# Transformer block: chunked relative-position attention, gated short convolution, squared-ReLU MLP

A Trainium2 kernel in Tile, and a series of changes to it. Each change is traced through the code, then its result is given.

The kernel splits each fp32 operand of its large products into high and low parts and sums partial products on TensorE, with `hT` holding the input times `norm1_g`, transposed; the row scale of the norm is applied after the products. `qkv_stages` projects eight pairs of heads, and `weave` interleaves the attention of one pair (`main`) with the projection of the next (`fill`), with `later` and `step` delaying chosen work. `pin` chains every matmul and transpose in code order, and `gate` places an instruction after the newest pinned one. During attention PSUM holds two `mm`, three `tp`, one two-bank `s` and one `av` slot. Most gate tiles, convolution, merge and MLP follow through `t_layout` and `t_stages`, with partial results parked in DRAM tiles.

## The reference

~~~python
import jax, jax.numpy as jnp
from jax import lax
import numpy as np
D_MODEL = 1024
BATCH = 1
SEQ = 1024
DEPTH = 1
CHUNK = 64
N_PREV_CHUNKS = 8
BAND_CHUNKS = N_PREV_CHUNKS + 1
N_HEADS = 16
HEAD_DIM = 64
D_ATTN = N_HEADS * HEAD_DIM
D_CONV = D_MODEL
CONV_WIDTH = 3
MAX_REL = 256
D_FF = 4 * D_MODEL
N_BRANCHES = 2
EPS = 1e-6
NEG_INF = -1e30
kernel_name = "chunk_causal_hybrid_attn_shortconv_block"
def rms_norm(x, g):
    xf = x.astype(jnp.float32)
    y = xf * lax.rsqrt(jnp.mean(xf * xf, axis=-1, keepdims=True) + EPS)
    return (y * g.astype(jnp.float32)).astype(x.dtype)
def chunk_band(t):
    b, nc, c, h, dh = t.shape
    tp = jnp.pad(t, ((0, 0), (N_PREV_CHUNKS, 0), (0, 0), (0, 0), (0, 0)))
    band = jnp.stack([tp[:, o:o + nc] for o in range(BAND_CHUNKS)], axis=2)
    return band.reshape(b, nc, BAND_CHUNKS * c, h, dh)
def chunked_relpos_attention(q, k, v, q_norm_g, k_norm_g, rel_bias):
    b, s, _ = q.shape
    nc = s // CHUNK
    kw = BAND_CHUNKS * CHUNK
    q = rms_norm(q.reshape(b, nc, CHUNK, N_HEADS, HEAD_DIM), q_norm_g)
    k = rms_norm(k.reshape(b, nc, CHUNK, N_HEADS, HEAD_DIM), k_norm_g)
    v = v.reshape(b, nc, CHUNK, N_HEADS, HEAD_DIM)
    kb = chunk_band(k)
    vb = chunk_band(v)
    q_idx = jnp.arange(CHUNK)[:, None]
    k_idx = jnp.arange(kw)[None, :]
    dist = q_idx - k_idx + N_PREV_CHUNKS * CHUNK
    rel_idx = jnp.clip(dist, -MAX_REL, MAX_REL) + MAX_REL
    bias = rel_bias[:, rel_idx].astype(jnp.float32)
    key_chunk = jnp.arange(nc)[:, None] + (jnp.arange(kw) // CHUNK)[None, :] - N_PREV_CHUNKS
    valid = key_chunk >= 0
    scale = HEAD_DIM ** -0.5
    scores = jnp.einsum('bnqhd,bnkhd->bnhqk', q, kb).astype(jnp.float32) * scale
    scores = scores + bias[None, None]
    scores = jnp.where(valid[None, :, None, None, :], scores, NEG_INF)
    probs = jax.nn.softmax(scores, axis=-1).astype(vb.dtype)
    out = jnp.einsum('bnhqk,bnkhd->bnqhd', probs, vb)
    return out.reshape(b, s, D_ATTN)
def gated_short_conv(bg, cg, xc, conv_w, conv_b):
    s = xc.shape[1]
    u = cg * xc
    up = jnp.pad(u, ((0, 0), (CONV_WIDTH - 1, 0), (0, 0)))
    conv = conv_b + sum(conv_w[j] * up[:, j:j + s] for j in range(CONV_WIDTH))
    return bg * conv
def setup_inputs(seed: int = 0) -> dict:
    key = jax.random.key(seed)
    ks = jax.random.split(key, 20)
    f32 = jnp.float32
    d_in = 3 * D_ATTN + 3 * D_CONV
    return {
        "x": jax.random.normal(ks[0], (BATCH, SEQ, D_MODEL), f32),
        "norm1_g": 1.0 + 0.05 * jax.random.normal(ks[1], (D_MODEL,), f32),
        "w_in": jax.random.normal(ks[2], (D_MODEL, d_in), f32) * D_MODEL ** -0.5,
        "q_norm_g": 1.0 + 0.05 * jax.random.normal(ks[3], (HEAD_DIM,), f32),
        "k_norm_g": 1.0 + 0.05 * jax.random.normal(ks[4], (HEAD_DIM,), f32),
        "rel_bias": 0.5 * jax.random.normal(ks[5], (N_HEADS, 2 * MAX_REL + 1), f32),
        "conv_w": jax.random.normal(ks[6], (CONV_WIDTH, D_CONV), f32) * CONV_WIDTH ** -0.5,
        "conv_b": 0.02 * jax.random.normal(ks[7], (D_CONV,), f32),
        "w_attn_proj": jax.random.normal(ks[8], (D_ATTN, D_MODEL), f32) * D_ATTN ** -0.5,
        "w_conv_proj": jax.random.normal(ks[9], (D_CONV, D_MODEL), f32) * D_CONV ** -0.5,
        "w_gate": jax.random.normal(ks[10], (D_MODEL, N_BRANCHES * D_MODEL), f32) * D_MODEL ** -0.5,
        "b_gate": 0.02 * jax.random.normal(ks[11], (N_BRANCHES * D_MODEL,), f32),
        "w_out": jax.random.normal(ks[12], (D_MODEL, D_MODEL), f32) * D_MODEL ** -0.5,
        "norm2_g": 1.0 + 0.05 * jax.random.normal(ks[13], (D_MODEL,), f32),
        "w_up": jax.random.normal(ks[14], (D_MODEL, D_FF), f32) * D_MODEL ** -0.5,
        "w_down": jax.random.normal(ks[15], (D_FF, D_MODEL), f32) * D_FF ** -0.5,
    }
def reference(x, norm1_g, w_in, q_norm_g, k_norm_g, rel_bias, conv_w, conv_b,
              w_attn_proj, w_conv_proj, w_gate, b_gate, w_out, norm2_g, w_up, w_down):
    for _ in range(DEPTH):
        h = rms_norm(x, norm1_g)
        proj = jnp.einsum('bsd,de->bse', h, w_in)
        q, k, v, bg, cg, xc = jnp.split(
            proj,
            [D_ATTN, 2 * D_ATTN, 3 * D_ATTN,
             3 * D_ATTN + D_CONV, 3 * D_ATTN + 2 * D_CONV],
            axis=-1)
        y_attn = chunked_relpos_attention(q, k, v, q_norm_g, k_norm_g, rel_bias)
        y_conv = gated_short_conv(bg, cg, xc, conv_w, conv_b)
        y_attn = jnp.einsum('bse,ed->bsd', y_attn, w_attn_proj)
        y_conv = jnp.einsum('bse,ed->bsd', y_conv, w_conv_proj)
        gates = jax.nn.sigmoid(jnp.einsum('bsd,de->bse', h, w_gate) + b_gate)
        g_attn, g_conv = jnp.split(gates, 2, axis=-1)
        merged = g_attn * y_attn + g_conv * y_conv
        x = x + jnp.einsum('bsd,de->bse', merged, w_out)
        h2 = rms_norm(x, norm2_g)
        u = jnp.square(jax.nn.relu(jnp.einsum('bsd,df->bsf', h2, w_up)))
        x = x + jnp.einsum('bsf,fd->bsd', u, w_down)
    return x
_drawn_inputs = setup_inputs
def setup_inputs(seed=0):
    import zlib
    import numpy as np
    out = dict(_drawn_inputs(seed))
    spreads = {}
    factors = {'q_norm_g': 8.0, 'k_norm_g': 8.0, 'conv_b': 5.523, 'b_gate': 8.0}
    for name, (base, spread) in spreads.items():
        noise = np.random.default_rng([zlib.crc32(name.encode()), seed]).standard_normal(out[name].shape)
        drawn = base * np.exp(spread * noise) if base else spread * noise
        out[name] = __import__('jax').numpy.asarray(drawn.astype(out[name].dtype))
    for name, factor in factors.items():
        out[name] = (out[name] * factor).astype(out[name].dtype)
    return out
~~~

## The kernel

This version passes the check below.

~~~python
from contextlib import ExitStack
import concourse.bass as bass
import concourse.tile as tile
from concourse import mybir
from concourse._compat import with_exitstack
from concourse.masks import make_identity
F32 = mybir.dt.float32
F32R = mybir.dt.float32r
AF = mybir.ActivationFunctionType
ALU = mybir.AluOpType
AX = mybir.AxisListType
PSUM = bass.MemoryType.PSUM
DRAM = bass.MemoryType.DRAM
P = 128
S = 1024
D = 1024
NH = 16
DH = 64
FF = 4096
NT = S // P
ND = D // P
HC = 512
EPS = 1e-6
NEG = -1e30
C_BG = 0
C_CW = 16
C_CB = 40
C_GQ = 48
C_GK = 49
C_G1 = 50
C_G2 = 58
NSV = 66
@with_exitstack
def block_kernel(ctx, tc, x, xt, wqkv, wcnv, wgate, wcp, wap, wout, wup, wdown,
                 biasw, svec, out):
    nc = tc.nc
    const = ctx.enter_context(tc.tile_pool(name="const", bufs=1))
    apool = ctx.enter_context(tc.tile_pool(name="apool", bufs=2))
    dram = ctx.enter_context(tc.tile_pool(name="dram", bufs=1, space=DRAM))
    psmm = ctx.enter_context(tc.tile_pool(name="psmm", bufs=2, space=PSUM))
    sv = const.tile([P, NSV], F32, name="sv")
    nc.sync.dma_start(sv[:], svec)
    ident = const.tile([P, P], F32, name="ident")
    make_identity(nc, ident)
    ones = const.tile([P, P], F32, name="ones")
    nc.gpsimd.memset(ones[:], 1.0)
    nhalf = const.tile([P, 4], F32, name="nhalf")
    nc.gpsimd.memset(nhalf[:], -0.5)
    gq8 = const.tile([P, 1], F32, name="gq8")
    nc.vector.tensor_scalar(gq8[:], sv[:, C_GQ:C_GQ + 1], DH ** -0.5, None, op0=ALU.mult)
    last = [None]
    def pin(ins):
        if last[0] is not None:
            tc.add_manual_dep(ins.ins, last[0].ins.name, mybir.DependencyInfo(
                mybir.DependencyClass.NoSync, mybir.DependencyReason.DATA), reason="order")
        last[0] = ins
    def matmul(ps, lhsT, rhs, start, stop):
        pin(nc.tensor.matmul(ps, lhsT, rhs, start=start, stop=stop))
    def transpose(o, i):
        pin(nc.tensor.transpose(o, i, ident[:]))
    def split(hi, lo, src, eng=None):
        return (nc.scalar.copy(hi, src),
                (eng or nc.vector).tensor_tensor(lo, src, hi.bitcast(F32), op=ALU.subtract))
    def gate(ins):
        tc.add_manual_dep(ins.ins, last[0].ins.name, mybir.DependencyInfo(
            mybir.DependencyClass.NoSync, mybir.DependencyReason.DATA), reason="order")
        return ins
    def fetch_w(src, shape, name, pool=None):
        raw = (pool or wp[0]).tile([P] + shape, F32, name=f"r_{name}", tag="raw",
                                   bufs=4 if pool else wp[2])
        nc.sync.dma_start(raw[:], src)
        return raw
    def split_w(raw, name, gated=False, eng=None):
        w = wp[0].tile([P, 2] + list(raw.shape[1:]), F32R, name=f"w_{name}", tag="w", bufs=wp[1])
        ins = split(w[:, 0], w[:, 1], raw[:], eng)
        if gated:
            for i in ins:
                gate(i)
        return w
    def load_w(src, shape, name):
        return split_w(fetch_w(src, shape, name), name)
    def load_t(src, name):
        return [load_w(src[u], [4, P], f"{name}_{u}") for u in range(2)]
    def rstd(y, t, v):
        nc.gpsimd.tensor_tensor(y, v, nhalf[:, :v.shape[1]], op=ALU.pow)
        nc.gpsimd.tensor_tensor(t, y, y, op=ALU.mult)
        nc.gpsimd.tensor_tensor(t, t, v, op=ALU.mult)
    turn = [0]
    banks = [(psmm, "mm")] * 2
    def bank(name):
        pool, tag = banks[turn[0] % len(banks)]
        turn[0] += 1
        return pool.tile([P, HC], F32, name=name, tag=tag)
    def t_stages(src, mov, evac, name, order=None):
        st = {}
        def load():
            st["w"] = load_t(src, name)
        def mm(c, kt):
            def go():
                if kt == 0:
                    st[c] = bank(f"ps_{name}_{c}")
                w = st["w"][kt // 4]
                for n, (i, j) in enumerate(((0, 0), (1, 0), (0, 1))):
                    matmul(st[c][:], w[:, i, kt % 4, :], mov[c][:, j, kt, :],
                           kt == 0 and n == 0, kt == ND - 1 and n == 2)
                if kt == ND - 1:
                    evac(c, st[c])
            return go
        return load, [[mm(c, kt) for kt in range(ND)] for c in range(2)]
    def t_layout(*a):
        load, halves = t_stages(*a)
        load()
        for h in halves:
            for f in h:
                f()
    def new_act(name):
        return [apool.tile([P, 2, ND, HC], F32R, name=f"{name}{c}", tag="act") for c in range(2)]
    hT = new_act("hT")
    rr = const.tile([P, 2, NT], F32, name="rr")
    rb = const.tile([P, S], F32, name="rb")
    att = ExitStack()
    a1 = att.enter_context(tc.tile_pool(name="a1", bufs=2))
    wp = (a1, 6, 2)
    attp = ExitStack()
    pst = attp.enter_context(tc.tile_pool(name="pst", bufs=3, space=PSUM))
    pss = attp.enter_context(tc.tile_pool(name="pss", bufs=1, space=PSUM))
    psv = attp.enter_context(tc.tile_pool(name="psv", bufs=1, space=PSUM))
    aoD = [[dram.tile([2, P, HC], F32, name=f"aoD{p}_{c}") for c in range(2)]
           for p in range(NH // 2)]
    gD = [dram.tile([P, S], F32, name=f"gD{t}") for t in range(16)]
    mcD = [dram.tile([P, S], F32, name=f"mcD{t}") for t in range(ND)]
    def row_tile(pool, st):
        xg = pool.tile([P, ND, P], F32, name=f"xt{st}", tag="xt", bufs=3)
        nc.sync.dma_start(xg[:], xt[st])
        nc.vector.tensor_tensor(xg[:], xg[:],
                                sv[:, C_G1:C_G1 + ND].unsqueeze(2).to_broadcast([P, ND, P]),
                                op=ALU.mult)
        so = (st % 4) * P
        h = hT[st // 4]
        split(h[:, 0, :, so:so + P], h[:, 1, :, so:so + P], xg[:])
    def row_scale(pool, sts):
        n, a = len(sts), sts[0]
        w = pool.tile([P, 4, 4], F32, name=f"rw{a}", tag="rw")
        ss, v, y, t = (w[:, i, :n] for i in range(4))
        for st in sts:
            xn = pool.tile([P, D], F32, name=f"xn{st}", tag="xn")
            nc.sync.dma_start(xn[:], x[st * P:(st + 1) * P, :])
            nc.scalar.activation(xn[:], xn[:], AF.Square, accum_out=w[:, 0, st - a:st - a + 1])
        nc.gpsimd.tensor_scalar(v, ss, 1.0 / D, EPS, op0=ALU.mult, op1=ALU.add)
        nc.gpsimd.tensor_scalar(rr[:, 1, a:a + n], v, EPS, None, op0=ALU.mult)
        rstd(y, t, v)
        nc.gpsimd.tensor_scalar(t, t, -0.5, 1.5, op0=ALU.mult, op1=ALU.add)
        nc.gpsimd.tensor_tensor(rr[:, 0, a:a + n], y, t, op=ALU.mult)
    PA = [slice(0, DH), slice(DH, P)]
    class Pair:
        pass
    def qkv_stages(p):
        c = Pair()
        c.ao = [None] * 2
        c.q2, c.k2, c.kk, c.qn = [None] * 2, [None] * 2, [None] * 2, [None] * 2
        c.raw, c.ws = [None] * 4, [None] * 4
        def fetch(u, pool=None):
            c.raw[u] = fetch_w(wqkv[p, u], [2, 384], f"q{p}_{u}", pool)
        def cut(u, gated=True):
            c.ws[u] = split_w(c.raw[u], f"q{p}_{u}", gated)
        def mm(st, dt):
            hf, s4 = st // 4, st % 4
            def go():
                if st == 0 and dt == 0:
                    c.vt = a1.tile([P, NT, 2, 2, DH], F32R, name=f"vt{p}", tag="vt")
                if s4 == 0 and dt == 0:
                    c.qn[hf] = a1.tile([P, 4, 2, P], F32, name=f"qn{p}_{hf}", tag="qn")
                if dt == 0:
                    c.ps = bank(f"psq{p}_{st}")
                def mms(kt, ps, first, end):
                    for i, j in ps:
                        matmul(c.ps[:, :384], hT[hf][:, i, kt, s4 * P:(s4 + 1) * P],
                               c.ws[kt // 2][:, j, kt % 2, :], first and (i, j) == (0, 0),
                               end and (i, j) == (1, 0))
                if p == 0 and st == 0:
                    mms(dt, ((0, 0), (0, 1)), dt == 0, False)
                    if dt == ND - 1:
                        for kt in range(ND):
                            mms(kt, ((1, 0),), False, kt == ND - 1)
                else:
                    mms(dt, ((0, 0), (0, 1), (1, 0)), dt == 0, dt == ND - 1)
                if dt == ND - 1:
                    evac(st, c.ps)
            return go
        def evac(st, ps):
            hf, s4 = st // 4, st % 4
            qk = ps[:, 0:256].rearrange("p (a b) -> p a b", a=4)
            sq = a1.tile([P, 4, DH], F32, name=f"sq{p}_{st}", tag="sq")
            w = a1.tile([P, 4, 4], F32, name=f"qw{p}_{st}", tag="qw")
            ss, v, y, t = (w[:, i, :] for i in range(4))
            nc.scalar.square(sq[:], qk)
            nc.vector.tensor_reduce(ss, sq[:], axis=AX.X, op=ALU.add)
            nc.gpsimd.tensor_scalar(v, ss, 1.0 / DH, rr[:, 1, st:st + 1], op0=ALU.mult, op1=ALU.add)
            rstd(y, t, v)
            nc.gpsimd.tensor_scalar(t, t, -0.5, 1.5, op0=ALU.mult, op1=ALU.add)
            nc.gpsimd.tensor_tensor(y, y, t, op=ALU.mult)
            pv = ps[:, 256:384].rearrange("p (h d) -> p h d", h=2)
            vh, vl = c.vt[:, st, :, 0, :], c.vt[:, st, :, 1, :]
            nc.scalar.activation(vh, pv, AF.Copy, scale=rr[:, 0, st:st + 1])
            nc.vector.scalar_tensor_tensor(vl, pv, rr[:, 0, st:st + 1], vh.bitcast(F32),
                                           op0=ALU.mult, op1=ALU.subtract)
            def normed():
                gate(nc.vector.tensor_tensor(
                    c.qn[hf][:, s4].rearrange("p a (h d) -> p (a h) d", h=2),
                    qk, y.unsqueeze(2).to_broadcast([P, 4, DH]), op=ALU.mult))
            later(QN[0], normed)
        def tr_q(hf):
            def go():
                tq = pst.tile([P, HC], F32, name=f"tq{p}_{hf}", tag="tp")
                for s4 in range(4):
                    transpose(tq[:, s4 * P:(s4 + 1) * P], c.qn[hf][:, s4, 0, :])
                hl = a1.tile([P, 2, HC], F32R, name=f"qh{p}_{hf}", tag="qh", bufs=1)
                nc.scalar.activation(hl[:, 0], tq[:], AF.Copy, scale=gq8[:])
                nc.vector.scalar_tensor_tensor(hl[:, 1], tq[:], gq8[:], hl[:, 0].bitcast(F32),
                                               op0=ALU.mult, op1=ALU.subtract)
                q2 = c.q2[hf] = a1.tile([P, 2, HC], F32R, name=f"q2{p}_{hf}", tag="q2", bufs=3)
                for h in range(2):
                    nc.sync.dma_start(q2[PA[h], h, :].bitcast(F32), hl[PA[h], 0].bitcast(F32))
                    nc.sync.dma_start(q2[PA[1 - h], h, :].bitcast(F32), hl[PA[h], 1].bitcast(F32))
            return go
        def tr_k(hf):
            def go():
                tk = pst.tile([P, HC], F32, name=f"tk{p}_{hf}", tag="tp")
                for s4 in range(4):
                    transpose(tk[:, s4 * P:(s4 + 1) * P], c.qn[hf][:, s4, 1, :])
                kh = a1.tile([P, HC], F32R, name=f"kh{p}_{hf}", tag="kh", bufs=1)
                kk = c.kk[hf] = a1.tile([P, HC], F32R, name=f"kk{p}_{hf}", tag="kk", bufs=3)
                gk = sv[:, C_GK:C_GK + 1]
                nc.scalar.activation(kh[:], tk[:], AF.Copy, scale=gk)
                nc.vector.scalar_tensor_tensor(kk[:], tk[:], gk, kh[:].bitcast(F32),
                                               op0=ALU.mult, op1=ALU.subtract)
                k2 = c.k2[hf] = a1.tile([P, 2, HC], F32R, name=f"k2{p}_{hf}", tag="k2", bufs=3)
                for h in range(2):
                    for o in range(2):
                        nc.sync.dma_start(k2[PA[o], h, :].bitcast(F32), kh[PA[h]].bitcast(F32))
            return go
        tiles = [[mm(st, dt) for dt in range(ND)] for st in range(NT)]
        return c, fetch, cut, tiles, [[tr_q(hf), tr_k(hf)] for hf in range(2)]
    def skip():
        pass
    biast = {}
    def load_bias(p, h):
        if p >= NH // 2:
            return
        bt = biast[p, h] = a2.tile([P, 5 * P], F32, name=f"b{p}_{h}", tag="bias")
        nc.sync.dma_start(bt[:], biasw[2 * p + h])
        nc.gpsimd.memset(bt[0:64, 576:640], NEG)
        nc.gpsimd.memset(bt[64:128, 0:64], NEG)
    def unit_stages(p, c, m, h):
        lo = slice(h * DH, h * DH + DH)
        pr = {}
        def scores(b):
            i = 2 * m + b
            k0, k1 = P * max(0, i - 4), P * (i + 1)
            w = k1 - k0
            qo = (i % 4) * P
            def go():
                sc = pss.tile([P, 2 * HC], F32, name=f"s{p}_{h}_{i}", tag="s")
                q = c.q2[i // 4][:, h, qo:qo + P]
                for f in range(2):
                    a, e = max(k0, f * HC), min(k1, (f + 1) * HC)
                    if a < e:
                        o = f * HC
                        matmul(sc[:, a:e], q, c.k2[f][:, h, a - o:e - o], True, False)
                        matmul(sc[:, a:e], q[lo], c.kk[f][lo, a - o:e - o], False, True)
                pt = a2.tile([P, 5 * P], F32, name=f"p{p}_{h}_{i}", tag="pr", bufs=4)
                sm = a2.tile([P, 3], F32, name=f"sm{p}_{h}_{i}", tag="sm", bufs=4)
                pw = pt[:, :w]
                nc.vector.tensor_tensor_reduce(pw, sc[:, k0:k1], biast[p, h][:, 5 * P - w:], -1.0,
                                               3e38, ALU.add, ALU.min, sm[:, 0:1])
                nc.scalar.activation(pw, pw, AF.Exp, bias=sm[:, 0:1], scale=-1.0,
                                     accum_out=sm[:, 1:2])
                nc.vector.reciprocal(sm[:, 2:3], sm[:, 1:2])
                nc.vector.tensor_scalar(pw, pw, sm[:, 2:3], None, op0=ALU.mult)
                pr[b] = (pt, k0)
                if i == NT - 1:
                    load_bias(p + 1, h)
            return go
        j0 = max(0, 2 * m - 4)
        items = [(j, (0, 1)) for j in range(max(0, 2 * m - 3), 2 * m + 1)]
        if 2 * m - 4 >= 0:
            items.append((2 * m - 4, (0,)))
        items.append((2 * m + 1, (1,)))
        groups, n = [[]], 0
        for it in items:
            if n + len(it[1]) > 4:
                groups.append([])
                n = 0
            groups[-1].append(it)
            n += len(it[1])
        st = {"n": 0}
        def tr(g):
            def go():
                tp = pst.tile([P, HC], F32, name=f"tp{p}_{h}_{m}_{g}", tag="tp")
                n = 0
                for j, bs in groups[g]:
                    for b in bs:
                        src, k0 = pr[b]
                        transpose(tp[:, n * P:(n + 1) * P], src[:, j * P - k0:(j + 1) * P - k0])
                        n += 1
                pt = st[g] = a2.tile([P, 2, HC], F32R, name=f"pt{p}_{h}_{m}_{g}", tag="pt", bufs=3)
                split(pt[:, 0, :n * P], pt[:, 1, :n * P], tp[:, :n * P])
            return go
        def pv(g):
            def go():
                if g == 0:
                    st["av"] = psv.tile([P, 2 * P], F32, name=f"av{p}_{h}_{m}", tag="av")
                av, n = st["av"], 0
                for j, bs in groups[g]:
                    for t in range(2):
                        matmul(av[:, bs[0] * P:(bs[-1] + 1) * P],
                               c.vt[:, j, h].rearrange("p t d -> p (t d)"),
                               st[g][:, t, n * P:(n + len(bs)) * P],
                               st["n"] == 0, st["n"] == 2 * len(items) - 1)
                        st["n"] += 1
                    n += len(bs)
                if g == len(groups) - 1:
                    if m % 2 == 0:
                        c.ao[h] = a2.tile([P, 4 * P], F32, name=f"ao{p}_{h}_{m}", tag="ao", bufs=2)
                    nc.scalar.copy(c.ao[h][:, (m % 2) * 2 * P:(m % 2 + 1) * 2 * P], av[:])
                    if m % 2:
                        for t in range(2):
                            nc.sync.dma_start(aoD[p][m // 2][t, lo, :],
                                                c.ao[h][t * DH:(t + 1) * DH, :])
            return go
        k = len(groups)
        ts = [tr(g) for g in range(k)] + [skip] * (3 - k)
        vs = [pv(g) for g in range(k)] + [skip] * (3 - k)
        return [scores(0), scores(1)], ts, vs
    now = [0]
    due = {}
    def later(n, f):
        due.setdefault(now[0] + n, []).append(f)
    def step():
        now[0] += 1
        for f in due.pop(now[0], []):
            f()
    def weave(main, fill):
        done = 0
        for n, f in enumerate(main):
            f()
            upto = len(fill) * (n + 1) // len(main)
            for g in fill[done:upto]:
                g()
            done = upto
            step()
    def plan_weights(fetch, cut):
        for n, u, f in ((18, 0, fetch), (18, 1, fetch), (28, 0, cut), (36, 1, cut),
                        (38, 2, fetch), (38, 3, fetch), (W2, 2, cut), (W3, 3, cut)):
            later(n, lambda f=f, u=u: f(u))
    W2, W3 = 60, 62
    QN = [7]
    pairs = [qkv_stages(p) for p in range(NH // 2)]
    cur, fetch, cut, tiles, trs = pairs[0]
    with tc.tile_pool(name="ln1", bufs=2) as ln1:
        row_tile(ln1, 0)
        for u in range(4):
            fetch(u, ln1)
        for u in range(4):
            cut(u, False)
        row_tile(ln1, 1)
        row_scale(ln1, [0])
        row_tile(ln1, 2)
        row_scale(ln1, [1, 2])
        plan_weights(*pairs[1][1:3])
        for st in range(NT):
            for n, f in enumerate(tiles[st]):
                f()
                if n == 0:
                    if st + 3 < NT:
                        row_tile(ln1, st + 3)
                    if st in (1, 3, 5):
                        row_scale(ln1, list(range(st + 2, min(st + 4, NT))))
                step()
            if st == 4:
                for f in trs[0]:
                    f()
        QN[0] = 5
    dg = [None]
    def diag(st):
        def go():
            if st == 0:
                dg[0] = a1.tile([P, NT, P], F32, name="dg", tag="qh", bufs=1)
            gate(nc.vector.tensor_scalar(dg[0][:, st, :], ident[:], rr[:, 0, st:st + 1], None,
                                         op0=ALU.mult))
        return go
    def spread_rows(c):
        def go():
            ps = bank(f"rb{c}")
            for s4 in range(4):
                matmul(ps[:, s4 * P:(s4 + 1) * P], ones[:], dg[0][:, 4 * c + s4, :], True, True)
            nc.scalar.copy(rb[:, c * HC:(c + 1) * HC], ps[:])
        return go
    att2 = ExitStack()
    a2 = att2.enter_context(tc.tile_pool(name="a2", bufs=2, side="right"))
    for h in range(2):
        load_bias(0, h)
    def gate_stages(t):
        def ev(c, ps):
            g = a1.tile([P, HC], F32, name=f"gp{t}_{c}", tag="sq")
            nc.vector.tensor_tensor(g[:], ps[:], rb[:, c * HC:(c + 1) * HC], op=ALU.mult)
            nc.sync.dma_start(gD[t][:, c * HC:(c + 1) * HC], g[:])
        load, halves = t_stages(wgate[t], hT, ev, f"g{t}")
        halves[0][0] = (lambda f: lambda: (load(), f()))(halves[0][0])
        return halves[0] + halves[1]
    prev = None
    NG = 4
    for p in range(NH // 2):
        nxt = None
        if p + 1 < NH // 2:
            nxt, fetch, cut, tiles, ntrs = pairs[p + 1]
            if p + 2 < NH // 2:
                plan_weights(*pairs[p + 2][1:3])
            fl = sum(tiles, [])
            fill = (fl[:10] + trs[1][:1] + fl[10:14] + trs[1][1:] + fl[14:42] + ntrs[0][:1]
                    + fl[42:46] + ntrs[0][1:] + fl[46:])
            if p == 0:
                n = fill.index(fl[47])
                fill[n:n] = [diag(st) for st in range(NT)]
                n = fill.index(fl[56])
                fill[n:n] = [spread_rows(0)]
                fill += [spread_rows(1)]
        else:
            gs = sum([gate_stages(t) for t in range(NG)], [])
            fill = gs[:10] + trs[1][:1] + gs[10:14] + trs[1][1:] + gs[14:]
            ntrs = None
        main = []
        for m in range(4):
            for h in range(2):
                u = unit_stages(p, cur, m, h)
                if prev is not None:
                    t, v = prev[1], prev[2]
                    main += [u[0][0], t[0], t[1], u[0][1], t[2], v[0], v[1], v[2]]
                else:
                    main += [u[0][0], skip, skip, u[0][1]] + [skip] * 4
                prev = u
        if nxt is None:
            t, v = prev[1], prev[2]
            main += [t[0], t[1], v[0], t[2], v[1], v[2]]
        weave(main, fill)
        cur, trs = nxt, ntrs
    att2.close()
    attp.close()
    wpool = ctx.enter_context(tc.tile_pool(name="wpool", bufs=2, side="right"))
    psx = ctx.enter_context(tc.tile_pool(name="psx", bufs=6, space=PSUM))
    banks = [(psx, "x")] * 3 + [(psmm, "mm")] + [(psx, "x")] * 3 + [(psmm, "mm")]
    for t in range(NG, 16):
        if t == NG + 2:
            wp = (wpool, 7, 2)
        for f in gate_stages(t):
            f()
    att.close()
    acc = [[None] * 2 for _ in range(ND)]
    with tc.tile_pool(name="bpool", bufs=2) as bpool:
        yc = [bpool.tile([P, 2, ND, HC], F32R, name=f"yc{c}", tag="b") for c in range(2)]
        with tc.tile_pool(name="cv", bufs=1) as cv:
            rb2 = cv.tile([P, S], F32, name="rb2")
            nc.vector.tensor_tensor(rb2[:], rb[:], rb[:], op=ALU.mult)
            for t in range(ND):
                cs = cv.tile([P, S], F32, name=f"cs{t}", tag="cs")
                u = cv.tile([P, S + 2], F32, name=f"u{t}", tag="u")
                y = cv.tile([P, S], F32, name=f"y{t}", tag="y")
                def ev_c(c, ps):
                    cc = slice(c * HC, (c + 1) * HC)
                    nc.vector.tensor_tensor(cs[:, cc], ps[:], rb2[:, cc], op=ALU.mult)
                def ev_x(c, ps):
                    nc.vector.tensor_tensor(u[:, 2 + c * HC:2 + (c + 1) * HC], ps[:],
                                            cs[:, c * HC:(c + 1) * HC], op=ALU.mult)
                def ev_b(c, ps):
                    yy = y[:, c * HC:(c + 1) * HC]
                    nc.vector.tensor_tensor(yy, ps[:], yy, op=ALU.mult)
                    split(yc[c][:, 0, t, :], yc[c][:, 1, t, :], yy)
                t_layout(wcnv[1, t], hT, ev_c, f"c{t}")
                nc.gpsimd.memset(u[:, 0:2], 0.0)
                t_layout(wcnv[2, t], hT, ev_x, f"x{t}")
                cw = [sv[:, C_CW + 8 * j + t:C_CW + 8 * j + t + 1] for j in range(3)]
                nc.vector.tensor_scalar(y[:], u[:, 2:], cw[2], sv[:, C_CB + t:C_CB + t + 1],
                                        op0=ALU.mult, op1=ALU.add)
                for j in (1, 0):
                    nc.vector.scalar_tensor_tensor(y[:], u[:, j:j + S], cw[j], y[:],
                                                   op0=ALU.mult, op1=ALU.add)
                nc.vector.tensor_tensor(y[:], y[:], rb[:], op=ALU.mult)
                t_layout(wcnv[0, t], hT, ev_b, f"b{t}")
        aoT = new_act("aoT")
        with tc.tile_pool(name="mg", bufs=2) as mg:
            for p in range(NH // 2):
                for c in range(2):
                    a = mg.tile([P, 2, HC], F32, name=f"a{p}_{c}", tag="a")
                    nc.sync.dma_start(a[:], aoD[p][c].rearrange("t q s -> q t s"))
                    nc.vector.tensor_tensor(a[:, 0], a[:, 0], a[:, 1], op=ALU.add)
                    split(aoT[c][:, 0, p, :], aoT[c][:, 1, p, :], a[:, 0])
            def gate_of(t, c):
                g = mg.tile([P, HC], F32, name=f"gl{t}_{c}", tag="gl")
                nc.sync.dma_start(g[:], gD[t][:, c * HC:(c + 1) * HC])
                nc.scalar.activation(g[:], g[:], AF.Sigmoid, bias=sv[:, C_BG + t:C_BG + t + 1])
                return g
            for t in range(ND):
                def ev(c, ps, t=t):
                    g = gate_of(ND + t, c)
                    nc.vector.tensor_tensor(g[:], ps[:], g[:], op=ALU.mult)
                    nc.sync.dma_start(mcD[t][:, c * HC:(c + 1) * HC], g[:])
                t_layout(wcp[t], yc, ev, f"cp{t}")
            mT = [bpool.tile([P, 2, ND, HC], F32R, name=f"mT{c}", tag="b") for c in range(2)]
            for t in range(ND):
                def ev(c, ps, t=t):
                    g = gate_of(t, c)
                    mc = mg.tile([P, HC], F32, name=f"mc{t}_{c}", tag="mc")
                    nc.sync.dma_start(mc[:], mcD[t][:, c * HC:(c + 1) * HC])
                    nc.vector.tensor_tensor(g[:], ps[:], g[:], op=ALU.mult)
                    nc.vector.tensor_tensor(g[:], g[:], mc[:], op=ALU.add)
                    split(mT[c][:, 0, t, :], mT[c][:, 1, t, :], g[:])
                t_layout(wap[t], aoT, ev, f"ap{t}")
        h2T = new_act("h2T")
        apl = ctx.enter_context(tc.tile_pool(name="apl", bufs=1, side="right"))
        rb2 = rb
        ssq = [apl.tile([P, HC], F32, name=f"ssq{c}") for c in range(2)]
        for t in range(ND):
            def ev(c, ps, t=t):
                a = acc[t][c] = apl.tile([P, HC], F32, name=f"acc{t}_{c}")
                nc.sync.dma_start(a.rearrange("p (s q) -> p s q", s=4),
                                    xt[4 * c:4 * c + 4, :, t, :].rearrange("s p q -> p s q"))
                nc.vector.tensor_tensor(a[:], ps[:], a[:], op=ALU.add)
                g2 = sv[:, C_G2 + t:C_G2 + t + 1]
                hi = h2T[c][:, 0, t, :]
                nc.scalar.activation(hi, a[:], AF.Copy, scale=g2)
                nc.vector.scalar_tensor_tensor(h2T[c][:, 1, t, :], a[:], g2, hi.bitcast(F32),
                                               op0=ALU.mult, op1=ALU.subtract)
                if t == 0:
                    nc.scalar.square(ssq[c][:], a[:])
                else:
                    sq = apl.tile([P, HC], F32, name=f"sq{t}_{c}", tag="sq2")
                    nc.scalar.square(sq[:], a[:])
                    nc.vector.tensor_tensor(ssq[c][:], ssq[c][:], sq[:], op=ALU.add)
            t_layout(wout[t], mT, ev, f"o{t}")
    def mean_square(c):
        ps = bank(f"ss2_{c}")
        cc = slice(c * HC, (c + 1) * HC)
        matmul(ps[:], ones[:], ssq[c][:], True, True)
        nc.vector.tensor_scalar(rb2[:, cc], ps[:], 1.0 / D, EPS, op0=ALU.mult, op1=ALU.add)
        nc.vector.reciprocal(rb2[:, cc], rb2[:, cc])
    with tc.tile_pool(name="mlp", bufs=2) as mlp:
        NK = FF // 256
        def up(k):
            ut = mlp.tile([P, 2, 2, S], F32R, name=f"ut{k}", tag="ut")
            def ev(f):
                def go(c, ps):
                    q = mlp.tile([P, HC], F32, name=f"rq{k}_{f}_{c}", tag="rq")
                    cc = slice(c * HC, (c + 1) * HC)
                    nc.vector.scalar_tensor_tensor(q[:], ps[:], 0.0, rb2[:, cc],
                                                   op0=ALU.max, op1=ALU.mult)
                    nc.vector.tensor_tensor(q[:], ps[:], q[:], op=ALU.mult)
                    split(ut[:, 0, f, cc], ut[:, 1, f, cc], q[:])
                return go
            s = [t_stages(wup[2 * k + f], h2T, ev(f), f"u{k}_{f}") for f in range(2)]
            for f in range(2):
                s[f][0]()
            for c in range(2):
                for f in range(2):
                    for n, g in enumerate(s[f][1][c]):
                        g()
                        if k == 0 and c == 0 and n == 3:
                            mean_square(f)
            return ut
        def down(k, ut):
            wd = [[load_w(wdown[2 * k + f, n], [4, P], f"d{k}_{f}_{n}") for f in range(2)]
                  for n in range(2)]
            for t in range(ND):
                for c in range(2):
                    ps = bank(f"pd{k}_{t}_{c}")
                    cc = slice(c * HC, (c + 1) * HC)
                    m = 0
                    for f in range(2):
                        for i, j in ((0, 0), (1, 0), (0, 1)):
                            matmul(ps[:], wd[t // 4][f][:, i, t % 4, :], ut[:, j, f, cc],
                                   m == 0, m == 5)
                            m += 1
                    a = acc[t][c]
                    nc.vector.tensor_tensor(a[:], ps[:], a[:], op=ALU.add)
                    if k == NK - 1:
                        nc.sync.dma_start(out[t * P:(t + 1) * P, cc], a[:])
        ut = up(0)
        for k in range(NK):
            nxt = up(k + 1) if k + 1 < NK else None
            down(k, ut)
            ut = nxt
def _layout(inputs):
    import numpy as np
    g = {k: np.asarray(v) for k, v in inputs.items()}
    c = np.ascontiguousarray
    w_in = g["w_in"]
    w = w_in[:, :3072].reshape(4, 2, P, 3, 8, P).transpose(4, 0, 2, 1, 3, 5)
    wqkv = c(w).reshape(8, 4, P, 2, 384)
    def units(a):
        n = a.shape[1] // P
        return c(a.reshape(2, 4, P, n, P).transpose(3, 0, 2, 1, 4))
    wcnv = np.stack([units(w_in[:, 3072 + 1024 * i:4096 + 1024 * i]) for i in range(3)])
    wdown = c(g["w_down"].reshape(32, P, 2, 4, P).transpose(0, 2, 1, 3, 4))
    xt = c(g["x"][0].reshape(8, P, 8, P).transpose(0, 3, 2, 1))
    idx = np.clip(np.arange(P)[:, None] - np.arange(5 * P)[None, :] + 512, -256, 256) + 256
    biasw = c(g["rel_bias"][:, idx])
    sv = np.concatenate([
        g["b_gate"].reshape(16, P).T,
        g["conv_w"].reshape(24, P).T,
        g["conv_b"].reshape(8, P).T,
        np.tile(g["q_norm_g"], 2)[:, None],
        np.tile(g["k_norm_g"], 2)[:, None],
        g["norm1_g"].reshape(8, P).T,
        g["norm2_g"].reshape(8, P).T], axis=1)
    return {
        "x": c(g["x"][0]), "xt": xt, "wqkv": wqkv, "wcnv": c(wcnv), "wgate": units(g["w_gate"]),
        "wcp": units(g["w_conv_proj"]), "wap": units(g["w_attn_proj"]),
        "wout": units(g["w_out"]), "wup": units(g["w_up"]), "wdown": wdown,
        "biasw": biasw, "svec": c(sv),
    }
def kernel(**inputs):
    import concourse.bacc as _bacc
    from concourse.bass_utils import run_bass_kernel_spmd as _run
    nc = _bacc.Bacc("TRN2", target_bir_lowering=False, num_devices=1)
    arrays, args = {}, []
    for name, a in _layout(inputs).items():
        arrays[f"in_{name}_dram"] = a
        args.append(nc.dram_tensor(f"in_{name}_dram", a.shape, mybir.dt.from_np(a.dtype),
                                   kind="ExternalInput").ap())
    args.append(nc.dram_tensor("out_0_dram", (D, S), F32, kind="ExternalOutput").ap())
    with tile.TileContext(nc) as tc:
        block_kernel(tc, *args)
    r = _run(nc, [arrays], core_ids=[0])
    import numpy as np
    return np.ascontiguousarray(r.results[0]["out_0_dram"].T)[None]
~~~

## The check

Each version is built for the chip and then run in the instruction-level simulator with its race detector on. The run must end, and the outputs must be finite and agree with the reference within bounds. A version can fail by a data race (a PSUM bank conflict among them), a semaphore race, a deadlock, NaN or inf, wrong values, a read of memory that it has not written, or a refusal by the build. The simulator fills memory that was never written with NaN and refuses most reads of bytes that still belong to an earlier tile. Tile gives a tile its slot at its first write; tiles of one tag take their slots in the order in which the code first writes them, while other ready work may be reordered; a deadlock over slots is found when the kernel is built.

## Change 1, to the kernel above

~~~diff
--- before.py
+++ after.py
@@ -39,7 +39,7 @@
     dram = ctx.enter_context(tc.tile_pool(name="dram", bufs=1, space=DRAM))
     psmm = ctx.enter_context(tc.tile_pool(name="psmm", bufs=2, space=PSUM))
     sv = const.tile([P, NSV], F32, name="sv")
-    nc.sync.dma_start(sv[:], svec)
+    nc.scalar.dma_start(sv[:], svec)
     ident = const.tile([P, P], F32, name="ident")
     make_identity(nc, ident)
     ones = const.tile([P, P], F32, name="ones")
@@ -67,7 +67,7 @@
         return ins
     def fetch_w(src, shape, name, pool=None):
         raw = (pool or wp[0]).tile([P] + shape, F32, name=f"r_{name}", tag="raw",
-                                   bufs=4 if pool else wp[2])
+                                   bufs=2 if pool else wp[2])
         nc.sync.dma_start(raw[:], src)
         return raw
     def split_w(raw, name, gated=False, eng=None):
@@ -129,15 +129,19 @@
            for p in range(NH // 2)]
     gD = [dram.tile([P, S], F32, name=f"gD{t}") for t in range(16)]
     mcD = [dram.tile([P, S], F32, name=f"mcD{t}") for t in range(ND)]
-    def row_tile(pool, st):
-        xg = pool.tile([P, ND, P], F32, name=f"xt{st}", tag="xt", bufs=3)
-        nc.sync.dma_start(xg[:], xt[st])
-        nc.vector.tensor_tensor(xg[:], xg[:],
-                                sv[:, C_G1:C_G1 + ND].unsqueeze(2).to_broadcast([P, ND, P]),
-                                op=ALU.mult)
+    XB = 4
+    def row_tile(pool, st, parts=1):
+        xg = pool.tile([P, ND, P], F32, name=f"xt{st}", tag="xt", bufs=XB)
         so = (st % 4) * P
         h = hT[st // 4]
-        split(h[:, 0, :, so:so + P], h[:, 1, :, so:so + P], xg[:])
+        n = ND // parts
+        ks = [slice(i * n, (i + 1) * n) for i in range(parts)]
+        for k in ks:
+            nc.sync.dma_start(xg[:, k], xt[st, :, k])
+        for k in ks:
+            g = sv[:, C_G1:C_G1 + ND][:, k].unsqueeze(2).to_broadcast([P, n, P])
+            nc.vector.tensor_tensor(xg[:, k], xg[:, k], g, op=ALU.mult)
+            split(h[:, 0, k, so:so + P], h[:, 1, k, so:so + P], xg[:, k])
     def row_scale(pool, sts):
         n, a = len(sts), sts[0]
         w = pool.tile([P, 4, 4], F32, name=f"rw{a}", tag="rw")
@@ -358,22 +362,24 @@
     pairs = [qkv_stages(p) for p in range(NH // 2)]
     cur, fetch, cut, tiles, trs = pairs[0]
     with tc.tile_pool(name="ln1", bufs=2) as ln1:
-        row_tile(ln1, 0)
+        row_tile(ln1, 0, 2)
         for u in range(4):
-            fetch(u, ln1)
+            fetch(u, ln1 if u < 2 else None)
         for u in range(4):
             cut(u, False)
         row_tile(ln1, 1)
         row_scale(ln1, [0])
         row_tile(ln1, 2)
+        row_tile(ln1, 3)
         row_scale(ln1, [1, 2])
         plan_weights(*pairs[1][1:3])
+        banks = [(psmm, "mm")] * 2 + [(pst, "tp")] * 2
         for st in range(NT):
             for n, f in enumerate(tiles[st]):
                 f()
                 if n == 0:
-                    if st + 3 < NT:
-                        row_tile(ln1, st + 3)
+                    if st + 4 < NT:
+                        row_tile(ln1, st + 4)
                     if st in (1, 3, 5):
                         row_scale(ln1, list(range(st + 2, min(st + 4, NT))))
                 step()
@@ -381,6 +387,7 @@
                 for f in trs[0]:
                     f()
         QN[0] = 5
+        banks = [(psmm, "mm")] * 2
     dg = [None]
     def diag(st):
         def go():
@@ -391,7 +398,7 @@
         return go
     def spread_rows(c):
         def go():
-            ps = bank(f"rb{c}")
+            ps = pst.tile([P, HC], F32, name=f"rb{c}", tag="tp")
             for s4 in range(4):
                 matmul(ps[:, s4 * P:(s4 + 1) * P], ones[:], dg[0][:, 4 * c + s4, :], True, True)
             nc.scalar.copy(rb[:, c * HC:(c + 1) * HC], ps[:])
@@ -420,11 +427,10 @@
             fill = (fl[:10] + trs[1][:1] + fl[10:14] + trs[1][1:] + fl[14:42] + ntrs[0][:1]
                     + fl[42:46] + ntrs[0][1:] + fl[46:])
             if p == 0:
-                n = fill.index(fl[47])
-                fill[n:n] = [diag(st) for st in range(NT)]
-                n = fill.index(fl[56])
-                fill[n:n] = [spread_rows(0)]
-                fill += [spread_rows(1)]
+                for st in range(NT):
+                    fill.insert(fill.index(fl[47 + st]), diag(st))
+                fill.insert(fill.index(fl[58]), spread_rows(0))
+                fill.append(spread_rows(1))
         else:
             gs = sum([gate_stages(t) for t in range(NG)], [])
             fill = gs[:10] + trs[1][:1] + gs[10:14] + trs[1][1:] + gs[14:]
~~~

The change loads `sv` from the scalar queue, splits the first `row_tile`, deepens `xt`, divides the first `raw` tiles between `ln1` and `a1`, rotates the first pair's `bank` over `psmm` and `pst`, and moves `diag` and `spread_rows`. Two things are to be checked: whether every `tp` slot is released without waiting on a later pinned matmul, and whether `ln1` fits in SBUF beside `a1`.

`turn` starts at 0, so the first pair's tiles 2, 3, 6 and 7 draw `tp` and the other four draw `mm`. `later(QN[0], normed)` waits 7 steps, so `gate` binds each tile's `normed` to the `dt` = 5 matmul of the next tile. Tiles 2 and 3 are thus released before `trs[0]`, which follows tile 4. Tile 7's `normed` is bound to `fl[6]` in the weave, ahead of `tr_q(1)` at fill index 10. Transposes are read by ungated instructions, and the `pt`, `q2`, `k2` and `kk` slots these need are unused or come back through `pv` of the unit before or `scores` of the pair before. `spread_rows` is read only by `nc.scalar.copy`, and every `diag` precedes it. Each `tp` release that a request waits for rests only on matmuls pinned before that request.

`ln1` holds `xt` 4 × 4096, `raw` 2 × 3072, `xn` 2 × 4096 and `rw` 2 × 64 bytes: 30,848 per partition. `const` takes 5,468 before padding, `apool` 65,536 and `a1` 108,672. The Trainium skill, page "SBUF — State Buffer", leaves about 208 KiB, or 212,992 bytes, after the DMA scratch. That leaves about 33,200, so `ln1` fits with about 2,300 bytes to spare for the padding of a few small tiles.

Verdict: it passes the check.

Result: the version passed the check.

## Change 2, on top of change 1

~~~diff
--- before.py
+++ after.py
@@ -67,7 +67,7 @@
         return ins
     def fetch_w(src, shape, name, pool=None):
         raw = (pool or wp[0]).tile([P] + shape, F32, name=f"r_{name}", tag="raw",
-                                   bufs=2 if pool else wp[2])
+                                   bufs=4 if pool else wp[2])
         nc.sync.dma_start(raw[:], src)
         return raw
     def split_w(raw, name, gated=False, eng=None):
@@ -364,7 +364,7 @@
     with tc.tile_pool(name="ln1", bufs=2) as ln1:
         row_tile(ln1, 0, 2)
         for u in range(4):
-            fetch(u, ln1 if u < 2 else None)
+            fetch(u, ln1)
         for u in range(4):
             cut(u, False)
         row_tile(ln1, 1)
@@ -387,7 +387,6 @@
                 for f in trs[0]:
                     f()
         QN[0] = 5
-        banks = [(psmm, "mm")] * 2
     dg = [None]
     def diag(st):
         def go():
@@ -398,7 +397,7 @@
         return go
     def spread_rows(c):
         def go():
-            ps = pst.tile([P, HC], F32, name=f"rb{c}", tag="tp")
+            ps = bank(f"rb{c}")
             for s4 in range(4):
                 matmul(ps[:, s4 * P:(s4 + 1) * P], ones[:], dg[0][:, 4 * c + s4, :], True, True)
             nc.scalar.copy(rb[:, c * HC:(c + 1) * HC], ps[:])
~~~

The change puts all four first `raw` tiles in `ln1` with four buffers, leaves `banks` rotating over `psmm` and `pst` during the weave, and lets `spread_rows` draw from `bank`. Two things are to be checked: whether `ln1`, with four `xt` and four `raw` buffers, fits in SBUF beside `a1`, and whether the `tp` slots serve both `bank` and the transposes without a circular wait.

`ln1` opens while `const`, `apool` and `a1` are open. `const` needs 5,468 bytes per partition before padding, and `apool` needs 2 × 32,768. In `a1`, `raw` takes 6,144, `w` 36,864, `vt` 16,384, `qn` 8,192, `sq` 4,096, `qw` 128, `qh` 4,096, `q2` 12,288, `kh` 2,048, `kk` 6,144 and `k2` 12,288, in all 108,672. The Trainium skill, page "SBUF — State Buffer", gives about 208 KiB, 212,992 bytes, once the DMA scratch is taken. No more than 33,316 bytes remain.

`ln1` now asks for `xt` 4 × 4096, `raw` 4 × 3072, `xn` 2 × 4096 and `rw` 2 × 64: 36,992 bytes. That exceeds the space by at least 3,676 bytes, and padding only widens the gap.

The `tp` slots hold no fault. Only the projection tile in progress and the one awaiting `normed` depend on later matmuls, and the third slot passes between transposes whose readers are ungated. The allocation of `ln1` is what cannot be made, so the kernel cannot be built.

Verdict: the build refuses it.

Result: the version was refused by the build.

~~~text
ValueError: Not enough space for pool "ln1" with 36.125 kb per partition, max_allocated=0 in MemoryType.SB. There was 32.3125 kb per partition left
  Pool allocated at kernel.py:364
  line 636, in kernel: block_kernel(tc, *args)
~~~

## Change 3, on top of change 1

~~~diff
--- before.py
+++ after.py
@@ -373,7 +373,6 @@
         row_tile(ln1, 3)
         row_scale(ln1, [1, 2])
         plan_weights(*pairs[1][1:3])
-        banks = [(psmm, "mm")] * 2 + [(pst, "tp")] * 2
         for st in range(NT):
             for n, f in enumerate(tiles[st]):
                 f()
@@ -387,7 +386,6 @@
                 for f in trs[0]:
                     f()
         QN[0] = 5
-        banks = [(psmm, "mm")] * 2
     dg = [None]
     def diag(st):
         def go():
~~~

The change drops both assignments of `banks` around the first pair, so its projection tiles use only the two `mm` slots of `psmm`, while `spread_rows` still takes `tp` from `pst`. Two things are to be checked: whether each `normed` frees its `mm` slot before the pinned matmul that needs it, and whether `spread_rows` obtains a `tp` slot that no later instruction holds.

In the first pair a tile's `evac` comes at step 8·`st` + 7 and `QN` is 7, so `normed` is gated on the `dt` = 5 matmul of tile `st` + 1. Tile `st` + 2, the next to need that `mm` slot, starts three stages later. Tile 7's `normed` falls after `fl[6]` of the weave, before `fl[8]` asks for its slot. Inside the weaves `QN` is 5. With at most 78 fills over at least 64 `main` entries, `normed` lands no more than six fills after its `evac`, while tile `st` + 2 begins at least nine fills after. Two `mm` slots therefore suffice.

`spread_rows(0)` is fill index 70, run in `main` index 58. The `tp` tiles just before it are the transposes of `main` 57 and 58. Their readers in `split` are ungated and write `pt`, whose three earlier holders are consumed by `pv` at `main` 53 to 55. A `tp` slot thus comes free without any later matmul. `nc.scalar.copy` then releases the one `spread_rows` took, and `spread_rows(1)` closes the list in the same way.

Verdict: it passes the check.

Result: the version passed the check.

## Change 4, on top of change 1

~~~diff
--- before.py
+++ after.py
@@ -364,7 +364,7 @@
     with tc.tile_pool(name="ln1", bufs=2) as ln1:
         row_tile(ln1, 0, 2)
         for u in range(4):
-            fetch(u, ln1 if u < 2 else None)
+            fetch(u, ln1)
         for u in range(4):
             cut(u, False)
         row_tile(ln1, 1)
~~~

The change fetches all four weight tiles of the first pair into the `raw` tag of `ln1`, which keeps two buffers, before the four `cut` calls. Two things are to be checked: whether `cut` on the first two tiles can release their `raw` slots without depending on the later two fetches, and whether each later DMA into `raw` waits until both readers in `split` have finished.

The four `fetch` calls first write `raw` in the order `u` = 0 to 3, and two slots serve `u` = 0 and 1 at once. `cut(0, False)` and `cut(1, False)` need only those two DMAs and a `w` slot in `a1`. `w` has six slots and this pair uses four. With `gated` false, `split_w` adds no tie to a matmul, and neither cut reads the tiles of `u` = 2 or 3. Both cuts therefore finish while the later fetches wait, and the slots they give up go to `u` = 2 and 3.

Each raw tile has two readers, the `nc.scalar.copy` and the `tensor_tensor` subtract in `split`. A tile's release depends on all of its accessors, although the readers of `u` = 0 stand after `fetch(2, ln1)` in the text. A slot is given at first write, so the DMA of `u` = 2 starts only when both readers of the earlier tile are done. `c.raw[u]` names its own tile, and each DMA fills all of [2, 384], so every cut reads its own complete weights.

Verdict: it passes the check.

Result: the version passed the check.

## Change 5, on top of change 1

~~~diff
--- before.py
+++ after.py
@@ -387,7 +387,6 @@
                 for f in trs[0]:
                     f()
         QN[0] = 5
-        banks = [(psmm, "mm")] * 2
     dg = [None]
     def diag(st):
         def go():
@@ -398,7 +397,7 @@
         return go
     def spread_rows(c):
         def go():
-            ps = pst.tile([P, HC], F32, name=f"rb{c}", tag="tp")
+            ps = bank(f"rb{c}")
             for s4 in range(4):
                 matmul(ps[:, s4 * P:(s4 + 1) * P], ones[:], dg[0][:, 4 * c + s4, :], True, True)
             nc.scalar.copy(rb[:, c * HC:(c + 1) * HC], ps[:])
~~~

The change leaves `banks` rotating over `psmm` and `pst` after the first pair and has `spread_rows` take its tile from `bank`. Two things are to be checked: whether the three `tp` slots serve projection tiles held until `normed` and the transposes of `tr` without a circular wait, and whether the slot `spread_rows` draws can be freed before any later pinned matmul.

`banks` alternates two `mm` entries with two `tp` entries. A projection tile keeps its slot until `normed`, which with `QN` 5 lands no more than six fills after `evac`, while the tile after next begins at least nine fills after. So at most two projection tiles can be tied to later matmuls at one time: one in progress and one awaiting `normed`. Even when both sit in `tp`, the third slot remains. It passes between transposes whose readers are ungated, and the `pt`, `q2` and `k2` slots behind those readers come back through `pv` and `scores` matmuls pinned earlier. No request for `tp` waits on a later matmul.

The first pair uses turns 0 to 7 and pair 1 uses 8 to 15; `fl[56]` takes turn 15. `spread_rows(0)` has turn 16 and `spread_rows(1)` turn 17, which both select `mm`. The last `mm` users were pair 1's tiles 4 and 5. Tile 5's `normed` runs at `main` index 47, while `spread_rows(0)` runs at 58, so both slots are free. The ungated `nc.scalar.copy` into `rb` then releases them.

Verdict: it passes the check.

Result: the version passed the check.

## Change 6, on top of change 1

~~~diff
--- before.py
+++ after.py
@@ -373,7 +373,6 @@
         row_tile(ln1, 3)
         row_scale(ln1, [1, 2])
         plan_weights(*pairs[1][1:3])
-        banks = [(psmm, "mm")] * 2 + [(pst, "tp")] * 2
         for st in range(NT):
             for n, f in enumerate(tiles[st]):
                 f()
~~~

The change removes the assignment that adds `pst` to `banks` before the first pair's tiles, so the later assignment restores the value `banks` already has. Two things are to be checked: whether two `mm` slots suffice when each tile is held until its delayed `normed`, and whether `tr_q`, `tr_k` and `spread_rows` still find free `tp` slots in their pinned order.

With the first list still `[(psmm, "mm")] * 2`, tile `st` + 2 of the first pair needs the slot of tile `st`. Its `normed` is due 7 steps after `evac`, at the `dt` = 5 stage of tile `st` + 1, and is gated on that matmul. Tile 7's `normed` is gated on `fl[6]`, and the next request for its slot is `fl[8]`. In the weaves the delay is 5 steps, six fills or fewer, against nine between `evac` and the start of tile `st` + 2. Two slots suffice.

`trs[0]` runs after tile 4 and takes two unused `tp` slots. `tr_q(1)` and `tr_k(1)` are fills 10 and 15, and the next pair's `ntrs[0]` are fills 44 and 49. Their readers need `qh` and `kh`, freed by DMAs into `q2` and `k2`; those tags have three buffers, enough for the three halves written by then. `diag(0)` takes `qh` at fill 51, after fill 44. `spread_rows(0)` at fill 70 follows transposes released by ungated `split`, and its own slot ends with `nc.scalar.copy`.

Verdict: it passes the check.

Result: the version passed the check.

## Change 7, on top of change 5

~~~diff
--- before.py
+++ after.py
@@ -387,6 +387,7 @@
                 for f in trs[0]:
                     f()
         QN[0] = 5
+        banks = [(psmm, "mm")] * 2
     dg = [None]
     def diag(st):
         def go():
~~~

The change restores `banks` to the two `mm` slots of `psmm` after the first pair, while `spread_rows` continues to draw from `bank`. Two things are to be checked: whether an `mm` slot can be free for `spread_rows(0)` before `fl[58]`, given the tile in progress and the gated `normed` of the one before, and whether `dg` is fully written before each `spread_rows` reads it.

The first weave has 78 fills over 64 `main` entries. `fl[55]`, the last stage of pair 1's tile 6, is fill 67 and runs in `main` index 55. `later(QN[0], normed)` with `QN` 5 puts its `normed` at the end of index 59, when 73 fills are done; the newest pinned matmul is then the last one of `fl[59]`. `spread_rows(0)` is fill 70, in index 58, between `fl[57]` and `fl[58]`.

There are two `mm` slots. Tile 6 holds one until that `normed`. Tile 7, opened by `fl[56]`, holds the other and ends only after `fl[63]`. The first matmul of `spread_rows(0)` needs a slot. Either release needs `fl[59]` or `fl[63]`, and `pin` orders both after the `spread_rows(0)` matmuls. The circle is closed, and later gated `cut` calls and `scores` stop behind it, still holding `raw` and `bias` slots.

`dg` is not at fault: `diag(7)` stands before `fl[54]`, ahead of both `spread_rows`. The slot wait alone deadlocks the build.

Verdict: it deadlocks.

Result: the version deadlocked.

~~~text
DeadlockException: Deadlock detected!
Tile r_q3_0_1608 (needed by I-1609, InstDMACopy from kernel.py::71) is waiting for a slot of tag 'raw' of pool 'a1' (bufs=2); all of that tag's slots are held by r_q2_2_1053, r_q2_3_1055.
Tile b1_1_1326 (needed by I-1327, InstDMACopy from kernel.py::255) is waiting for a slot of tag 'bias' of pool 'a2' (bufs=2); all of that tag's slots are held by b0_1_627, b1_0_1224.
Tile rb0_1309 (needed by I-1310, InstMatmult from kernel.py::58) is waiting for a slot of tag 'mm' of pool 'psmm' (bufs=2); all of that tag's slots are held by psq1_6_1158, psq1_7_1286.
If the tiles on a line above must be live at the same time, raise bufs= for their tag or give some of them another tag.
  line 636, in kernel: with tile.TileContext(nc) as tc:
~~~
